# A change to a kernel

A Trainium2 kernel in raw Bass. Each change is traced through the code before it is run; then its result is given, and at the end why.

## The inputs

From the reference program:

~~~python
D_MODEL = 1024
BATCH = 1
SEQ = 256
DEPTH = 2
N_A_LAYERS = DEPTH // 2
N_B_LAYERS = DEPTH - N_A_LAYERS
MIX_W = D_MODEL
MEM_LEN = 256
MEM_HEADS = 4
MEM_HEAD_DIM = 64
MEM_W = MEM_HEADS * MEM_HEAD_DIM
SEQ_MIX_W = MIX_W - MEM_W
HGRN_EXPAND = 128
HGRN_HEADS = SEQ_MIX_W // HGRN_EXPAND
HGRN_DK = HGRN_EXPAND
HGRN_DV = SEQ_MIX_W // HGRN_HEADS
HGRN_CHUNK = 64
SB_HEAD_DIM = 64
SB_HEADS = SEQ_MIX_W // SB_HEAD_DIM
SB_BLOCK = 128
A_IN_W = 4 * SEQ_MIX_W + MEM_W
B_IN_W = SEQ_MIX_W + MEM_W
N_GROUPS = 4
EXPERTS_PER_GROUP = 4
N_EXPERTS = N_GROUPS * EXPERTS_PER_GROUP
TOP_K_IN_GROUP = 2
D_EXPERT = 256
DEEPNORM_ALPHA = (2 * DEPTH) ** 0.25
DEEPNORM_BETA = (8 * DEPTH) ** -0.25
LN_EPS = 1e-5
RMS_EPS = 1e-6
DEPTH_2 = 1
N_MIXERS = 2
N_ATTN_LAYERS = (DEPTH_2 + N_MIXERS - 1) // N_MIXERS
N_SSM_LAYERS = DEPTH_2 // N_MIXERS
ATTN_HEAD_DIM = 64
ATTN_HEADS = D_MODEL // ATTN_HEAD_DIM
Q_BLOCK = 128
SSM_EXPAND = 2
SSM_D_INNER = SSM_EXPAND * D_MODEL
SSM_HEAD_DIM = 64
def setup_inputs(seed=0):
    out = dict(first_inputs(seed))
    for name, value in second_inputs(seed + 1).items():
        if name != "x":
            out[name + "_2"] = value
    return out
def setup_inputs(seed=0):
    import zlib
    import numpy as np
    out = dict(_drawn_inputs(seed))
    spreads = {}
    factors = {'mem': 3.185,
     'a_gnorm': 8.0,
     'w_mem_kv': 3.141,
     'b_group': 8.0,
     'b_router': 8.0,
     'ln_mix_b_2': 2.844,
     'ffn_conv_b_2': 8.0,
     'ln_ffn_b_2': 2.956,
     'ple_b_gate_2': 24.108}
    for name, (base, spread) in spreads.items():
        noise = np.random.default_rng([zlib.crc32(name.encode()), seed]).standard_normal(out[name].shape)
        drawn = base * np.exp(spread * noise) if base else spread * noise
        out[name] = __import__('jax').numpy.asarray(drawn.astype(out[name].dtype))
    for name, factor in factors.items():
        out[name] = (out[name] * factor).astype(out[name].dtype)
    return out
~~~

## The kernel

This version passes the check below. Parts that the changes do not touch are left out, as marked.

~~~python
import math
from contextlib import ExitStack
import concourse.bass as bass
from concourse import mybir
F32 = mybir.dt.float32
F32R = mybir.dt.float32r
I32 = mybir.dt.int32
I8 = mybir.dt.int8
ALU = mybir.AluOpType
ACT = mybir.ActivationFunctionType
AX = mybir.AxisListType.X
P = 128
D = 1024
T = 256
TB = T // P
KC = D // P
SEQ_W = 768
MEM_W = 256
HG_HEADS = 6
# ... lines 20 to 29 left out
ALPHA = 4 ** 0.25
ALPHA_2 = 2 ** 0.25
LN_EPS = 1e-5
# ... lines 33 to 36 left out
HALF = 2048
RING = 4
# ... lines 39 to 45 left out
AT = {}
_at = 0
for _name, _k in _sizes:
    AT[_name] = _at
    _at += _k
HALVES = _at
SLABS = 3 * RING
# ... lines 53 to 67 left out
    base = AT[f"E{layer}"]
# ... lines 69 to 76 left out
    base, slot = AT[f"E{layer}"], (AT[f"E{layer}"] + s) % RING
# ... lines 78 to 81 left out
    for layer in range(2):
# ... lines 83 to 90 left out
SETS = {"x": 0, "mem": 2, "O0": 4, "L1": 6, "L3": 10, "p": 14, "L4": 15, "L5": 19}
O_ROWS = {1: ((0, 1, 6, 7), (2, 3, 4, 5)), 2: ((0, 1, 2, 3), (4, 5, 6, 7))}
UNITS = {}
# ... lines 94 to 123 left out
def drained_by(name, who):
    upto = _order[:_order.index(name) + 1]
    return sum(who in UNITS[u][3] for u in upto)
def free_waits(name):
    i = _order.index(name)
    last = {}
# ... lines 130 to 135 left out
        self.eng, self.sem, self.n, self.dyn = eng, sem, 0, None
    def did(self, ins):
        ins.then_inc(self.sem, 1)
        self.n += 1
        return ins
    def settle(self, but=0):
        n = self.n - but
        self.eng.wait_ge(self.sem, n if self.dyn is None else self.dyn + n)
    def link(self, ins):
        self.did(ins)
        self.settle()
    def enter(self, i, per):
        self.dyn, self.at, self.per = i * per, self.n, per
# ... lines 149 to 151 left out
def build(nc, a, out, FAST_LIMIT=SLOTS):
    ctx = ExitStack()
    with ctx:
# ... lines 155 to 161 left out
        def sem(name):
            if name not in sems:
                sems[name] = ctx.enter_context(nc.semaphore(name))
            return sems[name]
# ... lines 166 to 168 left out
        x_res = sb("x_res", [P, TB, D])
        xt = sb("xt", [P, 2, KC, T], F32R)
        xt_hi, xt_lo = xt[:, 0, :, :], xt[:, 1, :, :]
        mixed = sb("mixed", [P, TB, D])
        gain = sb("gain", [P, 2, D])
        mt_hi = sb("mt_hi", [P, KC, T], F32R)
        mt_lo = sb("mt_lo", [P, KC, T], F32R)
# ... lines 176 to 183 left out
        zeros_r = sb("zeros_r", [P, P], F32R)
        ones = sb("ones", [P, P])
        neg_ones = sb("neg_ones", [P, P])
        before = sb("before", [P, P])
        upto = sb("upto", [P, P])
# ... lines 189 to 207 left out
        stats = sb("stats", [P, TB, 2, 6])
        mv = sb("mv", [P, TB, 2])
# ... lines 210 to 223 left out
        psum = ctx.enter_context(nc.psum_tensor("psum", [P, 8, 512], F32))
# ... lines 225 to 237 left out
        x_hi, x_lo = (t[:].rearrange("p (b k) t -> p b (k t)", b=TB) for t in (xt_hi, xt_lo))
# ... lines 239 to 251 left out
        half_used = sem("half_used")
        drained_a, drained_v = sem("drained_a"), sem("drained_v")
# ... lines 254 to 368 left out
                    sp.wait_ge(sem("mixed_ready"), 4)
# ... lines 370 to 489 left out
        hS = ar(6144, 2 * HG_HEADS, P)
        hg = ar(7680, TB, SEQ_W)
        spare = gain[:].rearrange("p g d -> p (g d)")
        hSx = spare[:, 768:1536].rearrange("p (h t) -> p h t", t=P)
# ... lines 494 to 506 left out
        c_pt = ar(6144, 2, 2, 384)
# ... lines 508 to 524 left out
        B_CHUNK = [0, 1, 6, 7, 2, 3, 4, 5]
        B_FILL = ["B_QM", "B_K1", "B_Q1", "B_K2", "B_Q2"]
        B_NEEDS = {0: "B_Q0", 2: "B_QM", 4: "B_Q1", 6: "B_Q2"}
        S_UNIT = [0, 1, 4, 5, 6, 7]
        C_FILL = ["C_Q1", "C_K1", "C_Q2", "C_K2", "C_Q3", "C_K3"]
        def slot(u):
            return (4, 6, 2)[u % 3]
# ... lines 532 to 556 left out
        def _(pe):
            def mm(o, l, r, start, stop, skip=False):
                return pe.matmul(o, l, r, start=start, stop=stop, skip_group_check=skip)
            def free(name):
                for u in free_waits(name):
                    for who, s in (("a", drained_a), ("v", drained_v)):
                        if who in UNITS[u][3]:
                            pe.wait_ge(s, drained_by(u, who))
# ... lines 565 to 574 left out
            def fm_products(h, bank, xh, xl, s=None, after=nothing):
                wh, wl = (w_half(h, w).rearrange("p (k n) -> p k n", k=8) for w in (w_hi, w_lo))
                order = [(c, k) for c in range(2) for k in range(KC)]
# ... lines 578 to 595 left out
            def tm256_block(name, b, xh, xl, after=nothing, ks=range(KC)):
                h, _, banks, _ = UNITS[name]
# ... lines 598 to 607 left out
            def tm_half(h, half, banks, xh, xl, after=nothing):
                pe.wait_ge(lo_split, h + 1)
                wh, wl = (w_half(h, w).rearrange("p (k n) -> p k n", k=4) for w in (w_hi, w_lo))
                for b in range(TB):
                    for kk in range(4):
                        k = 4 * half + kk
                        ts = slice(P * b, P * b + P)
                        for i, (x, w) in enumerate(passes(xh[:, k, ts], xl[:, k, ts], wh[:, kk, :], wl[:, kk, :])):
                            last = mm(psum[:, banks[b], :], x, w, k == 0 and i == 0, k == KC - 1 and i == 2)
# ... lines 617 to 633 stand in the diff
                bank = 4 + 2 * (s % 2)
# ... lines 635 to 648 left out
            def keep_busy(n, bank):
                for _ in range(n):
                    mm(psum[:, bank, :], zeros_r[:], zeros_r[:].rearrange("p (o n) -> p o n", o=1)
                       .to_broadcast([P, 4, P]), True, True)
# ... lines 653 to 742 left out
            pe.wait_ge(drained_a, drained_by("MK0", "a"))
# ... lines 744 to 746 left out
            pe.wait_ge(drained_a, drained_by("MV0", "a"))
            for p in range(3):
                for hh in range(2):
                    h = 2 * p + hh
# ... lines 751 to 759 stand in the diff
# ... lines 760 to 762 left out
                if h == 3:
                    pe.wait_ge(sem("mixed_ready"), 2)
# ... lines 765 to 767 left out
            def project(s):
                base = AT["O0"]
# ... lines 770 to 793 stand in the diff
                        half = 0 if k in O_ROWS[layer][0] else 1
# ... lines 795 to 806 stand in the diff
            def finish_projection(layer):
                project_chunks(layer, O_ROWS[layer][1][3:], 0).then_inc(sem("o_done"), 1)
# ... lines 809 to 812 left out
# ... lines 813 to 818 stand in the diff
            def raw_logits(layer, b):
                for k in range(KC):
                    if k % 4 == 0:
                        pe.wait_ge(sem("raw_out"), 4 * layer + 2 * b + k // 4 + 1)
# ... lines 823 to 840 left out
            def experts(layer):
                s = {n: sem(f"{n}{layer}") for n in MOE_SEMS}
                base = AT[f"E{layer}"]
# ... lines 844 to 852 left out
                def between(share):
# ... lines 854 to 862 left out
                else:
                    turn_raw(1, 1)
                    keep_busy(3, 7)
# ... lines 866 to 872 stand in the diff
                    for k in range(2 * r, 2 * r + 2):
                        for x in (x_hi, x_lo):
# ... lines 875 to 1064 left out
                    pe.wait_ge(sem("x_rest"), 2 * layer + b + 1)
# ... lines 1066 to 1090 left out
            def scores(u):
                kind, p = B_UNITS[u]
# ... lines 1093 to 1099 stand in the diff
                            rows = slice(64 * hh, 64 * hh + 64)
# ... lines 1101 to 1129 left out
            def product(u):
                kind, p = B_UNITS[u]
                if kind == "M":
                    pe.wait_ge(sem("mem_pt"), 4 + 2 * p + 2)
                    for m in range(2):
                        for hh in range(2):
                            h = 2 * p + hh
                            last = mm(psum[64 * hh:64 * hh + 64, slot(u), 0:T], mem_v[:, 1, m, 64 * h:64 * h + 64],
                                      mem_work(1, h)[:, m, :], m == 0, m == 1, skip=True)
# ... lines 1139 to 1145 stand in the diff
                        cs = slice(64 * (2 * p + hh), 64 * (2 * p + hh) + 64)
                        last = mm(psum[64 * hh:64 * hh + 64, slot(u), out_cols], mixed[:, n, cs], w[:, hh, cols],
                                  n == 0, n == 1, skip=True)
                return last
            def b_fill(u):
# ... lines 1151 to 1163 stand in the diff
                    scores(u)
# ... lines 1165 to 1202 left out
            def fox_scores(p):
                if p % 2 == 0:
# ... lines 1205 to 1211 stand in the diff
                    mm(o[hh][:, 0:P], c_q[rows[hh], p, 0:P], c_k[rows[hh], p, 0:P], True, False, skip=True)
                for hh in range(2):
                    mm(o[hh][:, P:384], c_q[rows[hh], p, P:T], c_k[rows[hh], p, :], False, False, skip=True)
                for hh in range(2):
                    h = 2 * p + hh
                    mm(o[hh][:, 0:384], c_pick[:, h:h + 1].to_broadcast([P, P]), c_rows,
                       False, False, skip=True)
# ... lines 1219 to 1221 left out
            def fox_turn(p):
# ... lines 1223 to 1226 left out
                        last = pe.transpose(o[:, P * n:P * n + P], w[:, P * n:P * n + P], ident[:])
# ... lines 1228 to 1244 stand in the diff
                if u < 8:
# ... lines 1246 to 1249 left out
            def row_block(h, b, xh, xl, bank, first, last_one):
                pe.wait_ge(lo_split, h + 1)
# ... lines 1252 to 1257 stand in the diff
                                                          wl[:, f, 512 * n:512 * n + 512])):
                            last = mm(psum[:, bank + 2 * b + n, :], x, w, first and f == 0 and i == 0,
                                      last_one and f == 1 and i == 2)
                if b:
                    last.then_inc(half_used, 1)
                return last
# ... lines 1264 to 1270 stand in the diff
            finish_projection(2)
# ... lines 1272 to 1306 left out
            def gate_tile(n, after=nothing):
# ... lines 1308 to 1310 left out
                for k in range(KC):
# ... lines 1312 to 1317 left out
                    for i, (x, w) in enumerate(passes(xt_hi[:, k, ts], xt_lo[:, k, ts], wh, wl)):
                        last = mm(o, x, w, k == 0 and i == 0 and n < len(GATE_TILES) - 1, k == KC - 1 and i == 2,
                                  skip=True)
# ... lines 1321 to 1336 left out
        def _(act):
            own = Tally(act, sem("act_own"))
            done = [0]
            def fn(o, i, f, **kw):
                return act.activation(o, i, f, **kw)
# ... lines 1342 to 1361 left out
            def split_block(s, b):
                for c in range(2):
                    act.wait_ge(tr_done, s + 2 * b + c + 1)
                    fn(of_block(xt_hi, b)[:, c, :, :], turned(b)[:, c, :, :], ACT.Copy).then_inc(tr_hi, 1)
# ... lines 1366 to 1371 stand in the diff
            fn(w_hi[:, 0, 0:HALF // 2], raw[:, 0, 0:HALF // 2], ACT.Copy).then_inc(sem("first_hi"), 1)
            split_set(1)
            act.wait_ge(raw_in[0], 32)
            fn(w_hi[:, 0, HALF // 2:], raw[:, 0, HALF // 2:], ACT.Copy).then_inc(hi_split, 1)
# ... lines 1376 to 1467 left out
                fn(squares[:, p, :], psum[:, p, :], ACT.Square).then_inc(sem("squared"), 1)
# ... lines 1469 to 1478 stand in the diff
                        fn(xt_raw[:, 4 * c:4 * c + 4, P * b:P * b + P], turned(b)[:, c, :, :], ACT.Copy)\
                            .then_inc(sem("raw_out"), 1)
                def round_x(b):
# ... lines 1482 to 1491 stand in the diff
                        .then_inc(gain_in, 16)
# ... lines 1493 to 1567 left out
                with act.Else():
# ... lines 1569 to 1574 stand in the diff
            act.preload_act_table_set("natural_log_exp_and_others")
# ... lines 1576 to 1594 left out
            def second(u):
                kind, p = B_UNITS[u]
                if kind == "M":
                    for hh in range(2):
                        mem_pt(1, 2 * p + hh, slot(u) + hh)
# ... lines 1600 to 1619 stand in the diff
            round_to(AT["C_V"] + 3)
# ... lines 1621 to 1646 left out
                last.then_inc(sem("fox_p"), 1)
# ... lines 1648 to 1660 stand in the diff
                    copy_unit(C_FILL[u], pair(c_q, u // 2 + 1), 0, HD_SCALE)
                elif u < 7:
# ... lines 1663 to 1668 stand in the diff
            split_block(SETS["L4"], 0)
# ... lines 1670 to 1674 left out
            act.wait_ge(half_used, AT["PP"] + 1)
# ... lines 1676 to 1717 left out
            def row_round(j):
                if j >= 4:
                    act.wait_ge(half_used, AT["DN"] + j - 3)
                q = 2 * (j % 4)
                fn(mt_hi[:, q:q + 2, :].rearrange("p k t -> p (k t)"), ff_a[:, 2 * j:2 * j + 2, :]
                   .rearrange("p k t -> p (k t)"), ACT.Copy).then_inc(sem("fa_hi"), 1)
# ... lines 1724 to 1729 stand in the diff
                round_to(AT["DN"] + j + 4)
# ... lines 1731 to 1745 left out
        def _(dve):
# ... lines 1747 to 1765 left out
            def rest(o, whole, hi):
                return dve.tensor_tensor(o, whole, hi.bitcast(F32), ALU.subtract)
            def split_set(s):
                dve.wait_ge(tr_hi, s + 1)
                if s in (2, 3):
                    hi, lo, c0 = mt_hi, mt_lo, 4 * (s - 2)
                else:
                    hi, lo, c0 = xt_hi, xt_lo, 4 * (s % 2)
# ... lines 1774 to 1777 left out
            def split_block(s, b):
                for c in range(2):
                    dve.wait_ge(tr_hi, s + 2 * b + c + 1)
                    rest(of_block(xt_lo, b)[:, c, :, :], turned(b)[:, c, :, :], of_block(xt_hi, b)[:, c, :, :])\
                        .then_inc(tr_lo, 1)
# ... lines 1783 to 1829 left out
            def a_logs(st):
# ... lines 1831 to 1849 left out
                L = LEVELS[i]
# ... lines 1851 to 1859 left out
            def a_scale(st):
# ... lines 1861 to 1873 left out
                L = LEVELS[i]
# ... lines 1875 to 1878 left out
            def a_merge(st):
# ... lines 1880 to 1891 left out
                else:
                    L = LEVELS[i]
# ... lines 1894 to 1955 left out
            for p in range(3):
# ... lines 1957 to 1964 left out
                if p:
                    last.then_inc(sem("mixed_ready"), 1)
                for h in ((), (0, 1), (2, 3))[p]:
                    last = mem_take(0, h, MEM_BANK[h])
                if p:
                    last.then_inc(sem("mixed_ready"), 1)
                if p == 1:
# ... lines 1972 to 1998 stand in the diff
                        cs = slice(512 * c, 512 * c + 512)
                        x = x_res[:, b, cs]
# ... lines 2001 to 2024 stand in the diff
# ... lines 2025 to 2030 left out
                if n == 4:
                    split_block(then, 0)
# ... lines 2033 to 2039 stand in the diff
                        dve.wait_ge(sem("o_done"), layer + 1)
                    else:
                        dve.wait_ge(half_used, h + 4)
                return ready
            def summed(layer):
                return lambda b, c: dve.wait_ge(sem("moe_done"), 4 * layer + 2 * b + c + 1)
            def place(layer, g):
                at = r_at[:, :, 4 * g:4 * g + 4].rearrange("p b (e o) -> p b e o", o=1)
                dve.tensor_tensor(perms[g % 2][:].rearrange("p b (e t) -> p b e t", t=SLOTS),
                                  slot_no[:, 0:SLOTS].rearrange("p (b e t) -> p b e t", b=1, e=1)
                                  .to_broadcast([P, TB, 4, SLOTS]),
                                  at.to_broadcast([P, TB, 4, SLOTS]), ALU.is_equal)\
# ... lines 2052 to 2068 stand in the diff
                    dve.wait_ge(gain_in, 32 * (n + 1))
# ... lines 2070 to 2072 left out
                def shift(b):
                    dve.wait_ge(rstd_ready, 3 + 2 * n + b + 1)
                    for c in range(2):
                        cs = slice(512 * c, 512 * c + 512)
                        dve.scalar_tensor_tensor(x_res[:, b, cs], x_res[:, b, cs], rstd[:, b:b + 1], gain[:, 1, cs],
                                                 ALU.mult, ALU.add).then_inc(ln_done, 1)
# ... lines 2079 to 2082 left out
                def scaled(b):
# ... lines 2084 to 2091 stand in the diff
                if layer == 0:
                    dve.wait_ge(sem("r_summed"), 1)
                    summed_w = psum[:, 6, 0:80].rearrange("p (n l e) -> p n l e", n=2, l=2)
# ... lines 2095 to 2115 stand in the diff
                own_one = r_fours.rearrange("p g (e o) -> p g e o", o=1).to_broadcast([P, 10, 4, 4])
# ... lines 2117 to 2151 left out
            def experts(layer):
                base = AT[f"E{layer}"]
# ... lines 2154 to 2208 left out
                    short_path()
# ... lines 2210 to 2216 stand in the diff
                .then_inc(drained_v, 1)
# ... lines 2218 to 2224 left out
            def softplus(u):
# ... lines 2226 to 2229 left out
                dve.scalar_tensor_tensor(b_s[:, p % 2, :, :], psum[:, slot(u):slot(u) + 2, 0:384], 0.0,
                                         b_s[:, p % 2, :, :], ALU.max, ALU.add).then_inc(sem("sb_sp"), 1)
            def mem_norm(h):
# ... lines 2233 to 2235 left out
                for b in range(TB):
# ... lines 2237 to 2245 stand in the diff
                elif u in (1, 3):
# ... lines 2247 to 2249 left out
                elif u == 5:
# ... lines 2251 to 2257 stand in the diff
                    if B_UNITS[u][0] == "M":
                        for hh in range(2):
                            mem_norm(2 * B_UNITS[u][1] + hh)
# ... lines 2261 to 2267 stand in the diff
            dve.wait_ge(sem("logits"), 1)
# ... lines 2269 to 2271 left out
            dve.scalar_tensor_tensor(f2, f1, -1.0, f1, ALU.mult, ALU.max).then_inc(sem("f_abs"), 1)
# ... lines 2273 to 2278 left out
            sums = psum[:, 5, 0:32].rearrange("p (b h) -> p b h", b=2)
# ... lines 2280 to 2300 left out
            def fox_norm(p):
# ... lines 2302 to 2304 left out
                for hh in range(2):
                    for b in range(TB):
                        w = c_p[:, p % 2, hh, 0:P] if b == 0 else c_p[:, p % 2, hh, P:384]
                        at = c + 2 * hh + b
                        last = dve.tensor_scalar(w, w, total[:, at:at + 1], None, ALU.mult)
# ... lines 2310 to 2316 stand in the diff
                if u in (1, 3, 5):
                    copy_unit(C_FILL[u], pair(c_k, u // 2 + 1), 1, ahead=2)
                if u < 7:
# ... lines 2320 to 2326 stand in the diff
                def at(n, per):
# ... lines 2328 to 2376 left out
            def row_rest(j):
                dve.wait_ge(sem("fa_hi"), j + 1)
                q = 2 * (j % 4)
                rest(mt_lo[:, q:q + 2, :].rearrange("p k t -> p (k t)"),
                     ff_a[:, 2 * j:2 * j + 2, :].rearrange("p k t -> p (k t)"),
                     mt_hi[:, q:q + 2, :].rearrange("p k t -> p (k t)")).then_inc(sem("fa_lo"), 1)
# ... lines 2383 to 2386 left out
            for j in range(FC // 2):
# ... lines 2388 to 2399 stand in the diff
                cs = slice(at % 512, at % 512 + width)
                dve.wait_ge(sem("gate_done"), n + 1)
                dve.tensor_tensor(pl_s[:, 2 * b + at // 512, cs], psum[:, GATE_BANK[n], 0:width],
                                  pl_bias[:, at:at + width], ALU.add).then_inc(sem("pl_sum"), 1)
            def gate_out(n):
                b, at, width = GATE_TILES[n]
                cs = slice(at, at + width)
# ... lines 2407 to 2428 left out
    both = np.stack([np.asarray(inputs["w_gate"]), np.asarray(inputs["w_up"])], axis=3)
    both = both.reshape(2, 16, 2, 4, 128, 512).transpose(0, 1, 2, 4, 3, 5)
# ... lines 2431 to 2449 left out
~~~

## The check

Each version is built for the chip and then run in the instruction-level simulator with its race detector on. The run must end, and the outputs must be finite and agree with the reference within bounds. A version can fail by a data race, a semaphore race, a deadlock, NaN or inf, wrong values, a read of memory that it has not written, or a refusal by the build. The simulator fills memory that was never written with NaN and refuses most reads of bytes that still belong to an earlier tile.

## Change 1, to the kernel above

~~~diff
--- before.py
+++ after.py
@@ -617,17 +617,24 @@
                         if (b, kk) == (1, 3):
                             last.then_inc(half_used, 1)
                         after((4 * b + kk + 1) / 8)
-            def tm_block(h, half, b, bank, xh, xl):
+            def tm_block(h, half, b, bank, xh, xl, fresh=True):
                 pe.wait_ge(lo_split, h + 1)
                 wh, wl = (w_half(h, w).rearrange("p (k n) -> p k n", k=4) for w in (w_hi, w_lo))
                 ts = slice(P * b, P * b + P)
                 for kk in range(4):
                     k = 4 * half + kk
                     for i, (x, w) in enumerate(passes(xh[:, k, ts], xl[:, k, ts], wh[:, kk, :], wl[:, kk, :])):
-                        last = mm(psum[:, bank, :], x, w, k == 0 and i == 0, k == KC - 1 and i == 2, skip=True)
+                        last = mm(psum[:, bank, :], x, w, fresh and k == 0 and i == 0, k == KC - 1 and i == 2,
+                                  skip=True)
                 if b:
                     last.then_inc(half_used, 1)
                 return last
+            def sums_set(n, b, j):
+                pe.wait_ge(sem("sums_set"), 4 * n + 2 * b + j + 1)
+            def mark(banks):
+                for bank in banks:
+                    mm(psum[:, bank, :], zeros_r[:], zeros_r[:].rearrange("p (o n) -> p o n", o=1)
+                       .to_broadcast([P, 4, P]), True, True, skip=True).then_inc(sem("marked"), 1)
             def turn(s, src, chunk0, n=4):
                 if s >= 2:
                     pe.wait_ge(tr_lo, s - 1)
@@ -751,9 +758,9 @@
                     cs = slice(P * h, P * h + P)
                     for b in range(TB):
                         o = psum[:, p, (2 * hh + b) * P:(2 * hh + b) * P + P]
-                        last = mm(o, hS[:, 2 * h + b, :], mixed[:, b, cs], True, b == 0)
+                        last = mm(o, hS[:, 2 * h + b, :], mixed[:, b, cs], hh == 0 and b == 0, b == 0, skip=True)
                         if b:
-                            last = mm(o, hSx[:, h, :], mixed[:, 0, cs], False, True)
+                            last = mm(o, hSx[:, h, :], mixed[:, 0, cs], False, True, skip=True)
                 last.then_inc(sem("hg_out"), 1)
             free("MV1")
             for h in range(4):
@@ -770,24 +777,23 @@
                 pe.wait_ge(sem("mixed_ready"), 4)
                 turn(s + 1, mixed, 4)
                 split_ready(s)
-                for half, j in ((0, 0), (0, 1)):
+                for j in range(2):
                     for b in range(TB):
-                        if j == 0:
-                            free(f"O0{b}")
-                        tm_block(base + 2 * half + j, half, b, 2 * b + j, xt_hi, xt_lo)
+                        sums_set(0, b, j)
+                        tm_block(base + j, 0, b, 2 * b + j, xt_hi, xt_lo, False)
                 split_ready(s + 1)
                 for j in range(2):
-                    last = tm_block(base + 2 + j, 1, 0, j, xt_hi, xt_lo)
+                    last = tm_block(base + 2 + j, 1, 0, j, xt_hi, xt_lo, False)
                 last.then_inc(sem("o_done"), 1)
                 pe.wait_ge(sem("r_sums_in"), 1)
                 mm(psum[:, 6, 0:80], ones[:], r_sums[:].rearrange("p n l e -> p (n l e)"), True, True)\
                     .then_inc(sem("r_summed"), 1)
                 for j in range(2):
-                    tm_block(base + 2 + j, 1, 1, 2 + j, xt_hi, xt_lo)
+                    tm_block(base + 2 + j, 1, 1, 2 + j, xt_hi, xt_lo, False)
                     if j == 0:
                         turn_raw(0, 0)
             def project_chunks(layer, ks, b, js=(0, 1)):
-                taken, chunks = (sem("b_taken"), B_CHUNK) if layer == 1 else (sem("fox_taken"), list(range(KC)))
+                at, chunks = (0, B_CHUNK) if layer == 1 else (8, list(range(KC)))
                 order = O_ROWS[layer][0] + O_ROWS[layer][1]
                 for j in js:
                     for k in ks:
@@ -795,12 +801,13 @@
                         kk = O_ROWS[layer][half].index(k)
                         h = AT[f"O{layer}"] + 2 * half + j
                         pe.wait_ge(lo_split, h + 1)
-                        pe.wait_ge(taken, chunks.index(k) + 1)
+                        pe.wait_ge(sem("unit_taken"), at + chunks.index(k) + 1)
+                        if k == order[0]:
+                            sums_set(layer, b, j)
                         wh, wl = (w_half(h, w).rearrange("p (k n) -> p k n", k=4)[:, kk, :] for w in (w_hi, w_lo))
                         ts = slice(P * b, P * b + P)
                         for i, (x, w) in enumerate(passes(mt_hi[:, k, ts], mt_lo[:, k, ts], wh, wl)):
-                            last = mm(psum[:, 2 * b + j, :], x, w, k == order[0] and i == 0,
-                                      k == order[-1] and i == 2, skip=True)
+                            last = mm(psum[:, 2 * b + j, :], x, w, False, k == order[-1] and i == 2, skip=True)
                         if b and kk == 3:
                             last.then_inc(half_used, 1)
                 return last
@@ -813,6 +820,7 @@
             def turn_raw(layer, b):
                 for c in range(2):
                     pe.wait_ge(sem("sum_ready"), 4 * layer + 2 * b + c + 1)
+                    pe.wait_ge(sem("sum_seen"), 4 * layer + 2 * b + c + 1)
                     for k in range(4 * c, 4 * c + 4):
                         last = pe.transpose(turned(b)[:, c, k % 4, :], x_res[:, b, P * k:P * k + P], ident[:])
                     last.then_inc(sem("raw_turned"), 1)
@@ -866,7 +874,7 @@
                     raw_logits(1, 1)
                     keep_busy(8, 7)
                     count_chosen()
-                    keep_busy(7, 7)
+                    keep_busy(5, 7)
                 pe.wait_ge(sem("placed"), layer + 1)
                 load = pe.value_load(load_max[0:1, 0:1], min_val=0, max_val=T)
                 def gather_block(g, r, bank, b):
@@ -1093,7 +1101,7 @@
                 if u in B_NEEDS:
                     pe.wait_ge(drained_v, drained_by(B_NEEDS[u], "v"))
                 if u >= 3:
-                    pe.wait_ge(sem("b_taken"), u - 2)
+                    pe.wait_ge(sem("unit_taken"), u - 2)
                 if kind == "M":
                     for b in range(TB):
                         for hh in range(2):
@@ -1139,7 +1147,7 @@
                 else:
                     pe.wait_ge(sem("sb_a"), p + 1)
                     last = weighted_values(u, p, b_a[:, p % 2, :, :])
-                last.then_inc(sem("b_o"), 1)
+                last.then_inc(sem("unit_out"), 1)
             def weighted_values(u, p, w):
                 for n, cols, out_cols in ((0, slice(0, T), slice(0, T)), (1, slice(T, 384), slice(P, T))):
                     for hh in range(2):
@@ -1151,13 +1159,13 @@
                 if u < len(B_FILL):
                     fm_half(B_FILL[u], xt_hi, xt_lo)
                     return
-                if u == 5:
-                    free("O10")
                 project_chunks(1, {5: (0, 1), 6: (6, 7), 7: (2,), 8: (3,), 9: (4,)}[u], 0)
                 if u >= 8:
-                    pe.wait_ge(sem("b_taken"), 6)
                     project_chunks(1, O_ROWS[1][0], 1, (u - 8,))
             for u in range(10):
+                if u == 8:
+                    pe.wait_ge(sem("unit_taken"), 6)
+                    mark((2, 3))
                 if u >= 2:
                     product(u - 2)
                 if u < 8:
@@ -1205,7 +1213,7 @@
                     pe.wait_ge(drained_a, drained_by(f"C_Q{p // 2}", "a"))
                     pe.wait_ge(drained_v, drained_by(f"C_K{p // 2}", "v"))
                 if p >= 3:
-                    pe.wait_ge(sem("fox_taken"), p - 2)
+                    pe.wait_ge(sem("unit_taken"), 8 + p - 2)
                 o = [psum[:, slot(p) + hh, :] for hh in range(2)]
                 rows = [slice(64 * hh, 64 * hh + 64) for hh in range(2)]
                 for hh in range(2):
@@ -1228,17 +1236,17 @@
                 last.then_inc(sem("fox_turned"), 1)
             def fox_out(p):
                 pe.wait_ge(sem("fox_pt"), p + 1)
-                weighted_values(p, p, c_pt[:, p % 2, :, :]).then_inc(sem("fox_o"), 1)
+                weighted_values(p, p, c_pt[:, p % 2, :, :]).then_inc(sem("unit_out"), 1)
             def c_fill(u):
                 if u < len(C_FILL):
                     fm_half(C_FILL[u], xt_hi, xt_lo)
                     return
-                if u == 6:
-                    free("O20")
+                if u == 7:
+                    pe.wait_ge(sem("unit_taken"), 8 + 6)
+                    mark((2, 3))
+                project_chunks(2, {6: (0, 1, 2), 7: (3,), 8: (4,), 9: (5, 6)}[u], 0)
                 if u in (7, 8):
-                    pe.wait_ge(sem("fox_taken"), 6)
                     project_chunks(2, O_ROWS[2][0], 1, (u - 7,))
-                project_chunks(2, {6: (0, 1, 2), 7: (3,), 8: (4,), 9: (5, 6)}[u], 0)
             for u in range(10):
                 if u >= 2:
                     fox_out(u - 2)
@@ -1252,6 +1260,8 @@
                 wh, wl = (w_half(h, w).rearrange("p (k n) -> p k n", k=2) for w in (w_hi, w_lo))
                 ts = slice(P * b, P * b + P)
                 for n in range(2):
+                    if h == AT["DN"]:
+                        sums_set(3, b, n)
                     for f in range(2):
                         for i, (x, w) in enumerate(passes(xh[:, f, ts], xl[:, f, ts],
                                                           wh[:, f, 512 * n:512 * n + 512],
@@ -1264,7 +1274,7 @@
             def down_block(j, b):
                 pe.wait_ge(sem("fa_lo"), j + 1)
                 q = 2 * (j % 4)
-                last = row_block(AT["DN"] + j, b, mt_hi[:, q:q + 2, :], mt_lo[:, q:q + 2, :], 0, j == 0,
+                last = row_block(AT["DN"] + j, b, mt_hi[:, q:q + 2, :], mt_lo[:, q:q + 2, :], 0, False,
                                  j == FC // 2 - 1)
                 if b == 0 and j == FC // 2 - 1:
                     last.then_inc(sem("down_b0"), 1)
@@ -1366,6 +1376,9 @@
             def copy_unit(name, dst, bank, scale=1.0, f=ACT.Copy):
                 used(UNITS[name][0] + UNITS[name][1] - 1)
                 fn(dst, psum[:, bank, 0:dst.free_size()], f, scale=scale).then_inc(drained_a, 1)
+            def set_sum(b, j, alpha):
+                fn(psum[:, 2 * b + j, :], x_res[:, b, 512 * j:512 * j + 512], ACT.Copy, scale=alpha)\
+                    .then_inc(sem("sums_set"), 1)
             act.preload_act_table_set("silu_and_others")
             split_set(0)
             act.wait_ge(sem("first_in"), 16)
@@ -1469,10 +1482,21 @@
             for h in range(4):
                 mem_pt(0, h, MEM_BANK[h])
             split_set(SETS["O0"])
+            act.wait_ge(sem("mixed_ready"), 1)
+            set_sum(0, 0, ALPHA)
+            set_sum(0, 1, ALPHA)
             round_to(AT["O0"] + 2)
             def experts(layer):
                 base = AT[f"E{layer}"]
                 s = {n: sem(f"{n}{layer}") for n in MOE_SEMS}
+                def raw_sum(b):
+                    if b == 0:
+                        act.wait_ge(sem("o_done"), layer + 1)
+                    else:
+                        act.wait_ge(half_used, AT[f"O{layer}"] + 4)
+                    for c in range(2):
+                        fn(x_res[:, b, 512 * c:512 * c + 512], psum[:, 2 * b + c, :], ACT.Copy)\
+                            .then_inc(sem("sum_ready"), 1)
                 def raw_out(b):
                     for c in range(2):
                         act.wait_ge(sem("raw_turned"), 4 * layer + 2 * b + c + 1)
@@ -1482,10 +1506,12 @@
                     act.wait_ge(ln_done, 8 * layer + 2 * b + 2)
                     act.wait_ge(half_used, AT[f"O{layer}"] + 4)
                     fn(x_hi[:, b, :], x_res[:, b, :], ACT.Copy).then_inc(sem("x_rounded"), 1)
+                raw_sum(0)
                 raw_out(0)
                 round_to(base)
+                raw_sum(1)
+                raw_out(1)
                 round_x(0)
-                raw_out(1)
                 round_x(1)
                 for i, v in enumerate((a["ln_ffn_g"], a["ln_ffn_b"])):
                     act.dma_start(gain[:, i, :], v[layer].rearrange("(o d) -> o d", o=1).to_broadcast([P, D]))\
@@ -1569,6 +1595,10 @@
                     short_path()
             act.wait_ge(half_used, AT["MV1"] + 1)
             fn(mem_v[:, 1, :, :].rearrange("p m c -> p (m c)"), psum[:, 3, :], ACT.Copy).then_inc(drained_a, 1)
+            act.wait_ge(sem("mixed_ready"), 3)
+            set_sum(1, 0, ALPHA)
+            act.wait_ge(drained_a, drained_by("MV1", "a"))
+            set_sum(1, 1, ALPHA)
             split_set(5)
             round_to(AT["O0"] + 6)
             experts(0)
@@ -1600,20 +1630,30 @@
                     return
                 act.wait_ge(sem("sb_log"), p + 1)
                 if p >= 2:
-                    act.wait_ge(sem("b_o"), S_UNIT[p - 2] + 1)
+                    act.wait_ge(sem("unit_out"), S_UNIT[p - 2] + 1)
                 fn(b_a[:, p % 2, :, :], psum[:, slot(u):slot(u) + 2, 0:384], ACT.Exp).then_inc(sem("sb_a"), 1)
-            def out_high(out, hi, u, chunk):
-                act.wait_ge(out, u + 1)
-                fn(mt_hi[:, chunk, :], psum[:, slot(u), 0:T], ACT.Copy).then_inc(hi, 1)
+            def out_high(at, u, chunk):
+                act.wait_ge(sem("unit_out"), at + u + 1)
+                fn(mt_hi[:, chunk, :], psum[:, slot(u), 0:T], ACT.Copy).then_inc(sem("unit_hi"), 1)
             for u in range(10):
+                if u == 8:
+                    for j in range(2):
+                        act.wait_ge(sem("marked"), j + 1)
+                        set_sum(1, j, ALPHA)
                 if u >= 2:
-                    out_high(sem("b_o"), sem("b_hi"), u - 2, B_CHUNK[u - 2])
+                    out_high(0, u - 2, B_CHUNK[u - 2])
+                if u == 5:
+                    act.wait_ge(drained_v, drained_by("B_Q2", "v"))
+                    set_sum(0, 1, ALPHA)
                 if u < 8:
                     first(u)
                 if 1 <= u <= 8:
                     second(u - 1)
                 if u < 6:
                     round_to(AT["B_KQ"] + 2 + u + 4 if u < 5 else AT["O1"] + 4)
+                if u == 4:
+                    act.wait_ge(drained_v, drained_by("B_K2", "v"))
+                    set_sum(0, 0, ALPHA)
             round_to(AT["E1"] + 2)
             experts(1)
             act.preload_act_table_set("natural_log_exp_and_others")
@@ -1648,13 +1688,20 @@
             def fox_pt(p):
                 act.wait_ge(sem("fox_turned"), p + 1)
                 if p >= 2:
-                    act.wait_ge(sem("fox_o"), p - 1)
+                    act.wait_ge(sem("unit_out"), 8 + p - 1)
                 fn(c_pt[:, p % 2, :, :], psum[:, slot(p):slot(p) + 2, 0:384], ACT.Copy).then_inc(sem("fox_pt"), 1)
             for u in range(10):
                 if u >= 2:
-                    out_high(sem("fox_o"), sem("fox_hi"), u - 2, u - 2)
+                    out_high(8, u - 2, u - 2)
+                if u == 6:
+                    act.wait_ge(drained_v, drained_by("C_K3", "v"))
+                    set_sum(0, 1, ALPHA_2)
                 if 1 <= u <= 8:
                     fox_pt(u - 1)
+                if u == 7:
+                    for j in range(2):
+                        act.wait_ge(sem("marked"), 2 + j + 1)
+                        set_sum(1, j, ALPHA_2)
                 if u < 8:
                     fox_probs(u)
                 if u in (0, 2, 4):
@@ -1663,6 +1710,9 @@
                     round_to(AT["C_QK"] + 2 + u + 4 if u < 6 else AT["O2"] + 4)
                 elif u == 8:
                     round_to(AT["O2"] + 6)
+                if u == 5:
+                    act.wait_ge(drained_a, drained_by("C_Q3", "a"))
+                    set_sum(0, 0, ALPHA_2)
             def pp_copy(b):
                 fn(pp[b], psum[:, 4 + 2 * b:6 + 2 * b, :].rearrange("p c n -> p (c n)"), ACT.Copy)\
                     .then_inc(sem("pp_out"), 1)
@@ -1724,6 +1774,9 @@
             act.wait_ge(sem("ff_free"), FC // 2 + 1)
             for j in range(4):
                 row_round(j)
+            for b in range(TB):
+                for j in range(2):
+                    set_sum(b, j, ALPHA_2)
             ff_pair(10)
             act.wait_ge(sem("ff_free"), FC // 2 + 2)
             for j in range(FC // 2):
@@ -1972,27 +2025,18 @@
                     split_to(AT["O0"] + 1)
             split_set(SETS["O0"])
             split_to(AT["O0"] + 2)
-            def norm(n, alpha, ready, then, whole=False, between=0, upto=0, scaled=0):
+            def norm(n, eps, ready, then, between=0, upto=0, scaled=0):
                 first = 3 + 2 * n
-                eps = LN_EPS / alpha ** 2 if whole else LN_EPS
-                def add(b, c):
-                    cs = slice(512 * c, 512 * c + 512)
-                    own.did(dve.scalar_tensor_tensor(x_res[:, b, cs], x_res[:, b, cs], alpha, psum[:, 2 * b + c, :],
-                                                     ALU.mult, ALU.add))
                 def measure(b, c):
-                    src = psum[:, 2 * b + c, :] if whole else x_res[:, b, 512 * c:512 * c + 512]
-                    own.did(dve.bn_stats(stats[:, b, c, :], src))
+                    own.did(dve.bn_stats(stats[:, b, c, :], psum[:, 2 * b + c, :]))
                 def gather_stats(b):
                     own.link(dve.bn_aggr(mv[:, b, :], stats[:, b, :, :].rearrange("p c s -> p (c s)")))
                     dve.tensor_scalar(var_eps[:, b:b + 1], mv[:, b, 1:2], eps, None, ALU.add)\
                         .then_inc(var_ready, 1)
                 def scale(b):
-                    x, g = x_res[:, b, :], gain[:, 0, :]
-                    src = x
-                    if whole:
-                        x, g = (v.rearrange("p (c n) -> p c n", c=2) for v in (x, g))
-                        src = psum[:, 2 * b:2 * b + 2, :]
-                    own.link(dve.scalar_tensor_tensor(x, src, mv[:, b, 0:1], g, ALU.subtract, ALU.mult))
+                    x, g = (v.rearrange("p (c n) -> p c n", c=2) for v in (x_res[:, b, :], gain[:, 0, :]))
+                    own.link(dve.scalar_tensor_tensor(x, psum[:, 2 * b:2 * b + 2, :], mv[:, b, 0:1], g,
+                                                      ALU.subtract, ALU.mult))
                 def shift(b):
                     dve.wait_ge(rstd_ready, first + b + 1)
                     for c in range(2):
@@ -2001,24 +2045,11 @@
                         dve.scalar_tensor_tensor(x, x, rstd[:, b:b + 1], gain[:, 1, cs], ALU.mult, ALU.add)\
                             .then_inc(ln_done, 1)
                 for b in range(TB):
-                    if whole:
-                        for c in range(2):
-                            ready(b, c)
-                            measure(b, c)
-                            if b and c == 0:
-                                split_block(then, 0)
-                    else:
-                        ready(b)
-                        add(b, 0)
-                        add(b, 1)
-                        if b and n == 5:
+                    for c in range(2):
+                        ready(b, c)
+                        measure(b, c)
+                        if b and c == 0 and n != 4:
                             split_block(then, 0)
-                        own.settle(1)
-                        measure(b, 0)
-                        own.settle(1)
-                        if n % 2 == 0:
-                            dve.nop().then_inc(drained_v, 1)
-                        measure(b, 1)
                     own.settle()
                     gather_stats(b)
                     dve.wait_ge(gain_in, 32 * (n + 1))
@@ -2033,7 +2064,7 @@
                 split_to(upto)
                 split_block(then, 1)
             def projected(layer):
-                def ready(b):
+                def ready(b, c=0):
                     h = AT[f"O{layer}"]
                     split_to(h + ((6, 6), (5, 5), (6, 6))[layer][b])
                     if b == 0:
@@ -2052,17 +2083,12 @@
                     .then_inc(sem(f"perm_ready{layer}"), 1)
             def mix_norm(layer):
                 n, ready = 2 * layer, projected(layer)
-                sum_ready = sem("sum_ready")
-                def sums(b):
+                sum_seen = sem("sum_seen")
+                def measure(b):
                     for c in range(2):
-                        cs = slice(512 * c, 512 * c + 512)
-                        dve.scalar_tensor_tensor(x_res[:, b, cs], x_res[:, b, cs], ALPHA, psum[:, 2 * b + c, :],
-                                                 ALU.mult, ALU.add).then_inc(sum_ready, 1)
-                    for c in range(2):
-                        dve.wait_ge(sum_ready, 4 * layer + 2 * b + c + 1)
-                        own.did(dve.bn_stats(stats[:, b, c, :], x_res[:, b, 512 * c:512 * c + 512]))
+                        dve.bn_stats(stats[:, b, c, :], psum[:, 2 * b + c, :]).then_inc(sum_seen, 1)
                     dve.nop().then_inc(drained_v, 1)
-                    own.settle()
+                    dve.wait_ge(sum_seen, 4 * layer + 2 * b + 2)
                     own.link(dve.bn_aggr(mv[:, b, :], stats[:, b, :, :].rearrange("p c s -> p (c s)")))
                     dve.tensor_scalar(var_eps[:, b:b + 1], mv[:, b, 1:2], LN_EPS, None, ALU.add).then_inc(var_ready, 1)
                 def scale(b):
@@ -2084,8 +2110,11 @@
                     dve.wait_ge(rstd_ready, 3 + 2 * n + b + 1)
                     own.did(dve.scalar_tensor_tensor(r_log[:, b, :], r_log[:, b, :], rstd[:, b:b + 1],
                                                      r_more[:, layer, :], ALU.mult, ALU.add))
+                def rest_x(b):
+                    dve.wait_ge(sem("x_rounded"), 2 * layer + b + 1)
+                    rest(x_lo[:, b, :], x_res[:, b, :], x_hi[:, b, :]).then_inc(sem("x_rest"), 1)
                 ready(0)
-                sums(0)
+                measure(0)
                 scale(0)
                 own.settle()
                 shift(0)
@@ -2095,21 +2124,20 @@
                     own.did(dve.tensor_scalar(r_less[:], summed_w[:, 0, :, :], -1.0, None, ALU.mult))
                     own.did(dve.tensor_tensor(r_more[:], summed_w[:, 1, :, :], r_bias[:], ALU.add))
                 ready(1)
-                sums(1)
+                measure(1)
                 scale(1)
                 unscaled(0)
                 own.settle()
                 scaled(0)
+                shift(1)
                 unscaled(1)
                 own.settle()
                 scaled(1)
                 own.settle()
                 choose(layer)
-                shift(1)
+                rest_x(0)
                 place_slots(layer)
-                for b in range(TB):
-                    dve.wait_ge(sem("x_rounded"), 2 * layer + b + 1)
-                    rest(x_lo[:, b, :], x_res[:, b, :], x_hi[:, b, :]).then_inc(sem("x_rest"), 1)
+                rest_x(1)
                 less_top()
             def choose(layer):
                 other = r_fours.rearrange("p g (o e) -> p g o e", o=1).to_broadcast([P, 10, 4, 4])
@@ -2210,7 +2238,7 @@
             split_set(5)
             mix_norm(0)
             experts(0)
-            norm(1, ALPHA, summed(0), whole=True, then=SETS["L1"], upto=AT["B_V"] + 3)
+            norm(1, LN_EPS / ALPHA ** 2, summed(0), then=SETS["L1"], upto=AT["B_V"] + 3)
             copy_unit("B_V0", mixed[:, 1, 0:512], 2)
             used(UNITS["B_V1"][0])
             dve.tensor_copy(mixed[:, :, 512:768], psum[:, 1, :].rearrange("p (b n) -> p b n", b=2))\
@@ -2237,9 +2265,9 @@
                     w = mem_work(1, h)[:, b, :]
                     last = dve.tensor_scalar(w, w, total[:, 2 * h + b:2 * h + b + 1], None, ALU.mult)
                 last.then_inc(sem("mem_norm"), 1)
-            def out_low(hi, taken, u, chunk):
-                dve.wait_ge(hi, u + 1)
-                rest(mt_lo[:, chunk, :], psum[:, slot(u), 0:T], mt_hi[:, chunk, :]).then_inc(taken, 1)
+            def out_low(at, u, chunk):
+                dve.wait_ge(sem("unit_hi"), at + u + 1)
+                rest(mt_lo[:, chunk, :], psum[:, slot(u), 0:T], mt_hi[:, chunk, :]).then_inc(sem("unit_taken"), 1)
             def b_drain(u):
                 if u == 0:
                     copy_unit("B_QM", b_qm[:].rearrange("p c t -> p (c t)"), 1, HD_SCALE)
@@ -2251,7 +2279,7 @@
                     split_to(AT["O1"] + 4)
             for u in range(10):
                 if u >= 2:
-                    out_low(sem("b_hi"), sem("b_taken"), u - 2, B_CHUNK[u - 2])
+                    out_low(0, u - 2, B_CHUNK[u - 2])
                 if u < 8:
                     maxima(u)
                     softplus(u)
@@ -2261,7 +2289,7 @@
                 b_drain(u)
             mix_norm(1)
             experts(1)
-            norm(3, ALPHA, summed(1), whole=True, then=SETS["L3"], upto=AT["C_V"] + 4)
+            norm(3, LN_EPS / ALPHA ** 2, summed(1), then=SETS["L3"], upto=AT["C_V"] + 4)
             f1, f2 = ar(4400, 32), ar(4432, 32)
             dve.wait_ge(sem("logits_t"), 1)
             dve.tensor_copy(logits_t[0:32, :], psum[0:32, 4, 0:T]).then_inc(sem("logits_copied"), 1)
@@ -2310,7 +2338,7 @@
                 last.then_inc(sem("fox_norm"), 1)
             for u in range(10):
                 if u >= 2:
-                    out_low(sem("fox_hi"), sem("fox_taken"), u - 2, u - 2)
+                    out_low(8, u - 2, u - 2)
                 if u < 8:
                     fox_peak(u)
                     fox_norm(u)
@@ -2320,7 +2348,7 @@
                     split_to(AT["C_QK"] + 2 + u + 4 if u < 6 else AT["O2"] + 4)
                 if u == 8:
                     split_to(AT["O2"] + 5)
-            norm(4, ALPHA_2, projected(2), then=SETS["L4"])
+            norm(4, LN_EPS, projected(2), then=SETS["L4"])
             split_to(AT["UP"] + 3)
             def ff_pair(j, i=None):
                 h = AT["UP"] + 2 * j
@@ -2388,12 +2416,12 @@
                 split_to(min(AT["DN"] + j + 4, AT["PG"] + 2))
                 if j + 4 < FC // 2:
                     row_rest(j + 4)
-            def downed(b):
+            def downed(b, c):
                 if b == 0:
                     dve.wait_ge(sem("down_b0"), 1)
                 else:
                     dve.wait_ge(half_used, AT["DN"] + FC // 2)
-            norm(5, ALPHA_2, downed, then=SETS["L5"], between=AT["PG"] + 3, scaled=HALVES)
+            norm(5, LN_EPS, downed, then=SETS["L5"], between=AT["PG"] + 3, scaled=HALVES)
             dve.wait_ge(sem("pl_bias_in"), 16)
             def gate_sum(n):
                 b, at, width = GATE_TILES[n]
~~~

### Trace

1. Hunks in order.
- `tm_block` gains `fresh`. New `sums_set` wait, and `mark`, a zero matmul over a whole bank with start True that increments `marked`.
- Head outputs, banks 0-2: start only at `hh == 0 and b == 0`.
- `project`, `project_chunks` and `row_block` accumulate on seeds in banks 0-3. `free("O..")` is removed.
- `turn_raw` also waits `sum_seen`; `keep_busy` goes from 7 to 5.
- `b_o/fox_o`, `b_hi/fox_hi`, `b_taken/fox_taken` merge into `unit_out`, `unit_hi`, `unit_taken`, offset 8 for fox.
- ScalarE: `set_sum` writes `alpha * x_res` into bank 2b+j. `raw_sum` copies banks 0-3 to `x_res`.
- VectorE: `norm` always reads PSUM. `mix_norm` only measures PSUM, and `shift(1)` and `rest_x` move.

2. Head outputs. For p=0, the first matmul starts at columns 0:128, clears bank 0's bits and sets those of 0:128. Then b=1 on 128:256 has start False: the bits are clear, so it overwrites and sets them, and the `hSx` product adds. For hh=1, b=0, columns 256:384 overwrite; b=1 does so on 384:512. The bank ends with all 512 columns set. The Trainium skill's PSUM page says ScalarE writes leave the bits alone and a later matmul without first_mm adds where they are set, so banks 0-2 carry a seed correctly.

3. Does bank 3 have set bits at O0? It last holds MV1, copied by `psum[:, 3, :]`. The flags of `tm256_block` are in lines left out. A start per 256 columns would leave the first half clear, and one start per bank would leave all set. No printed line decides, so this stays open. The same holds for banks 0 and 1 after `fm_products`, and for the banks before DN.

4. O0 seeds. `set_sum(0, 0)` and `(0, 1)` follow `mixed_ready >= 1`. VectorE increments it only `if p`, so value 1 means p=0 and p=1 are taken: banks 0 and 1 are free. `mixed_ready >= 3` means p=2 is taken: bank 2 is free. Bank 3 waits `drained_by("MV1", "a")`. PE's loop is j outer, b inner: it waits values 1, 3, 2, 4. ScalarE issues 1, 2 and, after experts-independent code, 3, 4. Wait 3 needs `mixed_ready >= 3`, and `half_used >= MV1+1` comes earlier on ScalarE; neither depends on O0 products. `round_to(AT["O0"] + 2)` sits before it, as it did.

5. Layer 1 counts. ScalarE emits 5 at the end of u=4, 6 at u=5, 7 and 8 at u=8. PE at u=5 runs `project_chunks(1, (0, 1), 0)`: j=0, k=0 waits 5; j=1 waits 6. ScalarE at u=5 first waits `unit_out >= 4`, which PE's `product(3)` gives before `b_fill(5)`. Its wait for B_Q2 on `drained_v` needs the u=4 fill, already issued by PE. At u=8 PE waits `unit_taken >= 6`. Unit 5 has slot (4, 6, 2)[2] = 2, the last user of banks 2 and 3; unit 8 does not exist. `mark((2, 3))` gives `marked` 1 and 2. ScalarE seeds 7 and 8 before `out_high(0, 6)`, and PE's u=8 j=0 block waits 7. Value 6 of `unit_taken` comes from VectorE's u=7 `out_low`, fed by ScalarE's u=7 `out_high`. No cycle here.

6. Layer 2 counts: 9 at u=5, 10 at u=6, 11 and 12 at u=7. PE's u=6 fill waits 9, then 10; the latter needs C_K3, drained by VectorE at u=5. At u=7 PE waits `unit_taken >= 14`: unit 5 is produced by `fox_out(5)` at the head of u=7, high by ScalarE's first line of u=7, low by VectorE's first. Good. Then `fox_pt(6)` on ScalarE precedes the seeds 11 and 12, while PE's `c_fill(7)` waits 11. If `fox_turn(6)` followed `c_fill(7)`, that would be a cycle. Lines 1246-1249, which hold that order, are left out. The printed u=6 seed before `fox_pt(5)` works with either order; the u=7 one needs the turn first. Open, not shown faulty.

7. Merged semaphores. Units 0-7 give `unit_out` 1-8 and fox gives 9-16, all from PE. `unit_hi` is only from ScalarE and `unit_taken` only from VectorE. `fox_scores(3)` waits 8+1=9; `fox_pt(2)` waits 9, for fox unit 0. `exp` in `second` waits `S_UNIT[p - 2] + 1`. Counts agree.

8. `mix_norm`'s `dve.nop().then_inc(drained_v, 1)` now precedes the wait on `sum_seen`. By the PSUM page, a nop's increment can fire before the reads finish. Does PE overwrite banks 0-3 on that alone? `turn_raw` waits both `sum_ready` (ScalarE's copies done) and `sum_seen` (VectorE's reads done) for each b and c, and later expert products follow in PE's queue. Closed for the printed users.

9. `raw_sum(0)` and `measure(0)` both start after `o_done`, both reading bank 0, then bank 1. The PSUM page says ScalarE-read with VectorE-read in one bank and quadrant also collides on silicon. The printed waits do not separate them. The bytes are only read, so there is no data dependence to violate. Whether the race detector reports two reads is not stated; this is the main B risk.

10. Who writes `x_res` before `set_sum` reads? After layer 0, the transposes of the same layer's input follow the last `ln_done`, and ScalarE has waited `tr_done` for them. `raw_sum` then overwrites `x_res[:, b]` after the O products, which waited for the seeds on the same engine. VectorE's `scale` in `mix_norm` overwrites what the transposes read; its guard, in 2070-2072, is left out, but PE's transposes themselves wait `sum_ready`, so any wait on them covers the new writer.

11. `norm(4)` no longer increments `drained_v`. Printed PE waits after `finish_projection(2)` use `lo_split`, `fa_lo` and `sums_set`; none uses `drained_v`. Eps: PSUM now holds alpha·x + projection, so LN_EPS fits n=4 and 5, while n=1 and 3 keep LN_EPS/ALPHA². The middle `split_block` is kept for 1, 3, 5 and skipped for 4, as before.

12. DN seeds: 13 to 16 in b, j order. `row_block` at h == AT["DN"] waits 12+2b+n+1, matching. `set_sum` follows `ff_free >= FC // 2 + 1`; pair banks are left out, so the freedom of banks 0-3 is not decidable. PE needs 13 before the j=0 product, while `ff_pair(10)` comes after the seeds on ScalarE; no printed dependence of the seeds on DN.

13. Expert reordering. `raw_sum(1)` waits `half_used >= O+4`, which the b=1 products give; `raw_out(1)` waits PE transposes. VectorE reaches `measure(1)` without any `x_rounded`, and `rest_x(0)` comes after `shift(1)`, so `round_x(0)` has its `ln_done`. No cycle.

14. Weighing: every printed count, seed order and reuse closes. Riskiest is the seed over existing written bits; the start flags at the head outputs and `mark` close it for the visible banks, with bank 3 at O0 and the fill banks open. Next come the paired reads of step 9 and the order of step 6. The forecast is a pass, with wrong values or a bank conflict as the alternatives.

Verdict before the run: it passes the check (chance of passing: 64 in 100).

### Result

The version failed with a data race.

~~~text
PsumBankConflict: PSUM bank conflict (core 0): Activation READ(psum) and the earlier DVE READ(psum) both use PSUM bank 0, partitions 0-31, and nothing orders them: the earlier instruction is DVE instruction #212 and engine Activation is only synchronized with DVE instructions through #210.
Prior Instruction I-8595 : DVE BNStats wait:S[o_done]>=1 out=[dt.float32@stats_set:[[24, 128], [1, 6]]] in=[dt.float32@psum_set:[[4096, 128], [1, 512]]]  update:S[sum_seen]++1
Current Instruction I-7093 : ACT Activation wait:S[o_done]>=1 out=[dt.float32@x_res_set:[[2048, 128], [1, 512]]] in=[dt.float32@psum_set:[[4096, 128], [1, 512]], 0, 1, 0] func=ActivationFunctionType.Copy  update:S[sum_ready]++1
~~~

## Why change 1 failed

Another version passed the same check. Against the failing version:

~~~diff
--- before.py
+++ after.py
@@ -820,7 +820,6 @@
             def turn_raw(layer, b):
                 for c in range(2):
                     pe.wait_ge(sem("sum_ready"), 4 * layer + 2 * b + c + 1)
-                    pe.wait_ge(sem("sum_seen"), 4 * layer + 2 * b + c + 1)
                     for k in range(4 * c, 4 * c + 4):
                         last = pe.transpose(turned(b)[:, c, k % 4, :], x_res[:, b, P * k:P * k + P], ident[:])
                     last.then_inc(sem("raw_turned"), 1)
@@ -1267,7 +1266,7 @@
                                                           wh[:, f, 512 * n:512 * n + 512],
                                                           wl[:, f, 512 * n:512 * n + 512])):
                             last = mm(psum[:, bank + 2 * b + n, :], x, w, first and f == 0 and i == 0,
-                                      last_one and f == 1 and i == 2)
+                                      last_one and f == 1 and i == 2, skip=True)
                 if b:
                     last.then_inc(half_used, 1)
                 return last
@@ -1490,11 +1489,8 @@
                 base = AT[f"E{layer}"]
                 s = {n: sem(f"{n}{layer}") for n in MOE_SEMS}
                 def raw_sum(b):
-                    if b == 0:
-                        act.wait_ge(sem("o_done"), layer + 1)
-                    else:
-                        act.wait_ge(half_used, AT[f"O{layer}"] + 4)
                     for c in range(2):
+                        act.wait_ge(sem("sum_seen"), 4 * layer + 2 * b + c + 1)
                         fn(x_res[:, b, 512 * c:512 * c + 512], psum[:, 2 * b + c, :], ACT.Copy)\
                             .then_inc(sem("sum_ready"), 1)
                 def raw_out(b):
~~~

The deciding rule: two engines may not access one PSUM bank and quadrant at once, reads against reads included. It comes from the Trainium skill's PSUM page, and the message applies it.

The change splits one reader into two. ScalarE's `raw_sum(0)` waits `act.wait_ge(sem("o_done"), layer + 1)` and copies `psum[:, 2 * b + c, :]` into `x_res`. VectorE's `measure(0)` waits the same `o_done` and runs `dve.bn_stats(stats[:, b, c, :], psum[:, 2 * b + c, :])` on the same banks. The message names I-8595 (BNStats, #212) and I-7093 (Activation) on bank 0, partitions 0-31, with Activation synchronized only through #210. Both wait `S[o_done]>=1`. For b=1 both wait on `half_used` at the same value, so banks 2 and 3 likely carry the same fault; not run.

Hunk 3 replaces those waits with `act.wait_ge(sem("sum_seen"), 4 * layer + 2 * b + c + 1)`. The increment sits on the bn_stats itself, so each copy starts after its bank's measurement completes. This cures the pair. Hunk 1 drops the `sum_seen` wait in `turn_raw`, now implied by `sum_ready`. Hunk 2 adds `skip=True` to the matmul in `row_block`. It does not order the two reads that the message names, and no run shown tells whether the version would have failed without it.

Before the change, VectorE's `sums` alone read the banks and wrote `x_res`. A chip could be harmed wherever the two reads overlap: the page measured ScalarE-read with VectorE-read raising `PSUM_COLLISION`, mostly with wrong data.

The trace in hindsight. Step 9 reached the exact pair and then let it go: "The bytes are only read, so there is no data dependence to violate. Whether the race detector reports two reads is not stated". A data dependence is the wrong test for two engines in one PSUM bank and quadrant. The page it cites counts reads against reads as a collision, and the check reports the unordered pair as a data race. The printed code showed identical waits on `o_done`, no wait on `sum_seen` in `raw_sum`, and none on `sum_ready` in `measure`, so the fault was certain rather than a risk.

Step 8 holds for its own question, whether PE overwrites the banks too early. The `sum_seen` wait in `turn_raw` holds back PE's transposes and does nothing for ScalarE's reads, which step 8 did not examine. Step 13 looked at `raw_sum(1)` for cycles only and missed that `measure(1)` waits for the same `half_used` value. Step 14 named the paired reads of step 9 but ranked them behind the seeds, although step 9 had called them the main risk, and it forecast a pass on the ground that "every printed count, seed order and reuse closes". That ground does not cover the order of two reads. The counts recounted in steps 4, 5, 6 and 12 (`sums_set` 1 to 16) hold.

To carry over. When a change gives a PSUM bank a second reading engine, look for a wait that orders the two reads. A shared wait on the producer orders neither against the other, and unordered reads by two engines of one bank and quadrant can collide.
